# A change to a kernel

A Trainium2 kernel in Tile. Each change is traced through the code before it is run; then its result is given, and at the end why.

## The inputs

From the reference program:

~~~python
D_MODEL = 2048
BATCH = 1
SEQ = 256
DEPTH = 2
N_A_LAYERS = DEPTH // 2
N_B_LAYERS = DEPTH - N_A_LAYERS
NSA_HEADS = 16
NSA_KV_HEADS = 4
NSA_GROUP = NSA_HEADS // NSA_KV_HEADS
NSA_HEAD_DIM = D_MODEL // NSA_HEADS
CMP_BLOCK = 32
CMP_STRIDE = 16
CMP_HIDDEN = 4 * NSA_HEAD_DIM
SEL_BLOCK = 64
SEL_TOPK = 16
WINDOW = 512
FORCE_SCORE = 1.0e4
NSA_IN_COLS = NSA_HEADS * NSA_HEAD_DIM + 6 * NSA_KV_HEADS * NSA_HEAD_DIM + 3 * NSA_HEADS
DIFF_HEADS = 16
DIFF_KV_HEADS = 4
DIFF_GROUP = DIFF_HEADS // DIFF_KV_HEADS
DIFF_HEAD_DIM = D_MODEL // (2 * DIFF_HEADS)
DIFF_KV_COLS = DIFF_KV_HEADS * 2 * DIFF_HEAD_DIM * 2
D_FF = 4 * D_MODEL
ROPE_THETA = 500000.0
ROPE_FRACTION = 4
Q_BLOCK = 128
NORM_EPS = 1e-6
kernel_name = "yoco_nsa_diffattn_hybrid"
_drawn_inputs = setup_inputs
def setup_inputs(seed: int = 0) -> dict:
    key = jax.random.key(seed)
    ks = jax.random.split(key, 20)
    f32 = jnp.float32
    nrm = lambda k, shape, s: jax.random.normal(k, shape, f32) * s
    dk, d = NSA_HEAD_DIM, DIFF_HEAD_DIM
    return {
        "x": nrm(ks[0], (BATCH, SEQ, D_MODEL), 1.0),
        "attn_norm_g": 1.0 + nrm(ks[1], (DEPTH, D_MODEL), 0.02),
        "mlp_norm_g": 1.0 + nrm(ks[2], (DEPTH, D_MODEL), 0.02),
        "final_norm_g": 1.0 + nrm(ks[3], (D_MODEL,), 0.02),
        "nsa_w_in": nrm(ks[4], (N_A_LAYERS, D_MODEL, NSA_IN_COLS), D_MODEL ** -0.5),
        "nsa_cmp_pos": nrm(ks[5], (N_A_LAYERS, 2, CMP_BLOCK, dk), 0.1),
        "nsa_cmp_w1": nrm(ks[6], (N_A_LAYERS, 2, CMP_BLOCK * dk, CMP_HIDDEN), (CMP_BLOCK * dk) ** -0.5),
        "nsa_cmp_w2": nrm(ks[7], (N_A_LAYERS, 2, CMP_HIDDEN, dk), CMP_HIDDEN ** -0.5),
        "nsa_w_out": nrm(ks[8], (N_A_LAYERS, D_MODEL, D_MODEL), D_MODEL ** -0.5),
        "kv_norm_g": 1.0 + nrm(ks[9], (D_MODEL,), 0.02),
        "kv_w_shared": nrm(ks[10], (D_MODEL, DIFF_KV_COLS), D_MODEL ** -0.5),
        "diff_w_q": nrm(ks[11], (N_B_LAYERS, D_MODEL, 2 * DIFF_HEADS * d), D_MODEL ** -0.5),
        "diff_lambda": nrm(ks[12], (N_B_LAYERS, 4, d), 0.1),
        "diff_subln_g": 1.0 + nrm(ks[13], (N_B_LAYERS, 2 * d), 0.02),
        "diff_w_out": nrm(ks[14], (N_B_LAYERS, DIFF_HEADS * 2 * d, D_MODEL), D_MODEL ** -0.5),
        "mlp_w_up": nrm(ks[15], (DEPTH, D_MODEL, D_FF), D_MODEL ** -0.5),
        "mlp_w_down": nrm(ks[16], (DEPTH, D_FF, D_MODEL), D_FF ** -0.5),
    }
def setup_inputs(seed=0):
    import zlib
    import numpy as np
    out = dict(_drawn_inputs(seed))
    spreads = {}
    factors = {'attn_norm_g': 6.256, 'final_norm_g': 2.935, 'kv_norm_g': 6.159, 'diff_subln_g': 7.152}
    for name, (base, spread) in spreads.items():
        noise = np.random.default_rng([zlib.crc32(name.encode()), seed]).standard_normal(out[name].shape)
        drawn = base * np.exp(spread * noise) if base else spread * noise
        out[name] = __import__('jax').numpy.asarray(drawn.astype(out[name].dtype))
    for name, factor in factors.items():
        out[name] = (out[name] * factor).astype(out[name].dtype)
    return out
~~~

## The kernel

This version passes the check below. Parts that the changes do not touch are left out, as marked.

~~~python
import heapq
import math
from contextlib import ExitStack
import concourse.bass as bass
import concourse.tile as tile
from concourse import mybir
from concourse._compat import with_exitstack
F32 = mybir.dt.float32
F32R = mybir.dt.float32r
AF = mybir.ActivationFunctionType
ALU = mybir.AluOpType
AX = mybir.AxisListType
P = 128
S = 256
D = 2048
NH = 16
DFF = 8192
# ... lines 18 to 24 stand in the diff
    ctx: ExitStack,
    tc: tile.TileContext,
    x_in: bass.AP,
    attn_norm_g: bass.AP,
    mlp_norm_g: bass.AP,
    final_norm_g: bass.AP,
    nsa_w_in: bass.AP,
    nsa_cmp_pos: bass.AP,
    nsa_cmp_w1: bass.AP,
    nsa_cmp_w2: bass.AP,
    nsa_w_out: bass.AP,
    kv_norm_g: bass.AP,
    kv_w_shared: bass.AP,
    diff_w_q: bass.AP,
    diff_lambda: bass.AP,
    diff_subln_g: bass.AP,
    diff_w_out: bass.AP,
    mlp_w_up: bass.AP,
    mlp_w_down: bass.AP,
    consts: bass.AP,
    out: bass.AP,
):
    nc = tc.nc
    cp = ctx.enter_context(tc.tile_pool(name="cp", bufs=1))
    sb = ctx.enter_context(tc.tile_pool(name="sb", bufs=2))
    pp = ctx.enter_context(tc.tile_pool(name="pp", bufs=2, space=bass.MemoryType.PSUM))
    uid = [0]
# ... lines 52 to 63 stand in the diff
    tasks = []
    seq = [0]
    class Task:
        def __init__(self, gen):
            self.gen = gen
            self.done = False
    def put(task, delay):
        seq[0] += 1
        heapq.heappush(tasks, (clock[0] + delay, seq[0], task))
    def spawn(gen, delay=0.0):
        task = Task(gen)
        put(task, delay)
        return task
    def step():
        _, _, task = heapq.heappop(tasks)
        try:
            put(task, next(task.gen))
        except StopIteration:
            task.done = True
    def tick():
        while tasks and tasks[0][0] <= clock[0]:
            step()
    def drain(*todo):
        for task in todo:
            while not task.done:
                clock[0] = max(clock[0], tasks[0][0])
                step()
    class Slots:
        def __init__(self, n):
            self.n = n
        def take(self):
            while self.n == 0:
                yield 0.3
            self.n -= 1
# ... lines 98 to 106 stand in the diff
    def mm3(o, lh, ll, rh, rl, start, stop):
        mm(o, lh, rh, start, False)
        mm(o, lh, rl, False, False)
        mm(o, ll, rh, False, stop)
    def split(h, l, src, scale=None):
        if scale is None:
            nc.scalar.activation(h, src, AF.Copy)
            nc.vector.tensor_tensor(l, src, h.bitcast(F32), ALU.subtract)
# ... lines 115 to 120 stand in the diff
    vmask = cst[:, 384:448]
    cosA = cst[:, 448:512].rearrange("p (t r) -> p t r", t=2)
    sinA = cst[:, 512:576].rearrange("p (t r) -> p t r", t=2)
# ... lines 124 to 153 stand in the diff
            plan.append(w[r * 512:(r + 1) * 512, c0:c0 + 512])
    win = nsa_w_in[0]
    for c in (4, 5):
        add_units(win, range(4), c * 512)
    order_c = [(6, 0, 0), (7, 0, 4), (8, 1, 0), (9, 1, 4)]
    for c, j, u0 in order_c:
        for u in range(4):
            add_units(win, [u], c * 512)
            add_units(nsa_cmp_w1[0, j], [u0 + u], 0)
# ... lines 163 to 170 stand in the diff
        for G in range(4):
            for c in range(4):
                add_units(mlp_w_up[layer], range(4), G * 2048 + c * 512)
            for c in range(4):
                add_units(mlp_w_down[layer], range(4 * G, 4 * G + 4), c * 512)
    mlp_plan(0)
    for c in range(2):
        add_units(kv_w_shared, range(4), c * 512)
    for c in range(4):
        add_units(diff_w_q[0], range(4), c * 512)
    for c, g in out_order():
        add_units(diff_w_out[0], [g], c * 512)
    mlp_plan(1)
    raws = {}
    units = {}
    pos = dict(raw=0, split=0, use=0)
    def issue_raw():
        i = pos["raw"]
        if i >= len(plan):
            return
        pos["raw"] += 1
        hv = []
        for hf in range(2):
            r = T([P, 2, 512], "raw")
            nc.sync.dma_start(r, plan[i][hf * 256:(hf + 1) * 256].rearrange("(k p) c -> p k c", p=P))
            hv.append(r)
        raws[i] = hv
    def issue_split():
        i = pos["split"]
        if i >= len(plan):
            return
        pos["split"] += 1
        us = []
        for r in raws.pop(i):
            h = T([P, 2, 512], "wh", F32R)
            l = T([P, 2, 512], "wl", F32R)
            split(h, l, r)
            us.append((h, l))
        units[i] = us
    def advance():
        with tc.high_priority():
            while pos["raw"] < min(len(plan), pos["use"] + 4):
                issue_raw()
            while pos["split"] < min(len(plan), pos["use"] + 2):
                issue_split()
    def next_unit():
        advance()
        i = pos["use"]
        pos["use"] += 1
        return units.pop(i)
    def unit_mm(us, ps, lhs, start, stop):
        for kk in range(4):
            wh, wl = us[kk // 2]
            h, l = lhs(kk)
            for t in range(2):
                ts = slice(t * P, (t + 1) * P)
                mm3(ps[t], h[:, ts], l[:, ts], wh[:, kk % 2, :], wl[:, kk % 2, :],
                    start and kk == 0, stop and kk == 3)
            tick()
    def new_stats():
        return T([P, 2, 4], "ss"), T([P, 2], "rs")
    def stat_chunk(ss, c):
        for t in range(2):
            junk = T([P, 512], "sa")
            nc.scalar.activation(junk, x[c][:, t, :], AF.Square, accum_out=ss[:, t, c:c + 1])
    def finish_stats(ss, rs):
        nc.vector.tensor_reduce(rs, ss, AX.X, ALU.add)
        nc.vector.tensor_scalar(rs, rs, 1.0 / D, EPS, ALU.mult, ALU.add)
        nc.gpsimd.tensor_tensor(rs, rs, lnh, ALU.pow)
    def xt_chunk(c, sets):
        for pr in range(2):
            if pr:
                yield 0.8
            tp = PT("tp")
            for kk in range(2):
                k = pr * 2 + kk
                for t in range(2):
                    transpose(tp[:, kk * 256 + t * P:kk * 256 + (t + 1) * P],
                                        x[c][:, t, k * P:(k + 1) * P], ident)
            for gf, th, tl in sets:
                for kk in range(2):
                    k = c * 4 + pr * 2 + kk
                    split(th[:, k, :], tl[:, k, :], tp[:, kk * 256:(kk + 1) * 256], gf(k))
    def new_xt():
        return T([P, 16, 256], "big", F32R), T([P, 16, 256], "big", F32R)
    def rope(dst, src, n, rot, ct, stb):
        h = rot // 2
        sv = src.rearrange("p t (n d) -> p t n d", n=n)
        dv = dst.rearrange("p t (n d) -> p t n d", n=n)
        b = T([P, 2, n, rot], "rb")
        for t in range(2):
            nc.gpsimd.tensor_tensor(b[:, t, :, 0:h], sv[:, t, :, h:rot],
                                    stb[:, t, None, 0:h].to_broadcast([P, n, h]), ALU.mult)
            nc.gpsimd.tensor_tensor(b[:, t, :, h:rot], sv[:, t, :, 0:h],
                                    stb[:, t, None, h:rot].to_broadcast([P, n, h]), ALU.mult)
        rv = dv[:, :, :, 0:rot]
        nc.gpsimd.tensor_tensor(rv, sv[:, :, :, 0:rot], ct[:, :, None, :].to_broadcast([P, 2, n, rot]), ALU.mult)
        nc.gpsimd.tensor_tensor(rv, rv, b, ALU.add)
    def evac_tok(ps, rs):
        o = T([P, 2, 512], "q")
# ... lines 271 to 279 stand in the diff
            tp = PT("tp")
            for hh in range(2):
# ... lines 282 to 315 stand in the diff
        ps = [PT("acc"), PT("acc")]
        for u in range(4):
            if before is not None:
                drain(before[u])
                tick()
            unit_mm(next_unit(), ps, xlhs(xh, xl, 4 * u), u == 0, u == 3)
            if between is not None:
                between(u)
        return ps
    def make_X(tok, X, j):
        yield 2.0
        ya = [T([P, 16, 4, 15], "q") for _ in range(2)]
        for pr in range(2):
            if pr:
                yield 1.5
            tp = PT("tp")
            for hh in range(2):
                for t in range(2):
                    h = pr * 2 + hh
                    transpose(tp[:, hh * 256 + t * P:hh * 256 + (t + 1) * P],
                                        tok[:, t, h * P:(h + 1) * P], ident)
            tv = tp.rearrange("p (h q) -> p h q", h=2)
            for a in range(2):
                src = tv[:, :, 16 * a:16 * a + 240].rearrange("p h (n b) -> p b h n", b=16)
                pb = pcol[:, j * 32 + 16 * a:j * 32 + 16 * a + 16]
                nc.vector.tensor_tensor(ya[a][:, :, 2 * pr:2 * pr + 2, :], src,
                                        pb[:, :, None, None].to_broadcast([P, 16, 2, 15]), ALU.add)
# ... lines 343 to 348 stand in the diff
        if j == 0:
            for c in range(4):
                stat_chunk(ss, c)
            finish_stats(ss, rs)
            nc.vector.tensor_scalar(nrs, rs, -1.0, None, ALU.mult)
# ... lines 354 to 372 stand in the diff
        nc.gpsimd.dma_start(w2[j], nsa_cmp_w2[0, j].rearrange("(k p) d -> p k d", p=P))
    kch = cp.tile([P, P], F32R, name="kch")
    kcl = cp.tile([P, P], F32R, name="kcl")
    vch = cp.tile([P, 4, P], F32R, name="vch")
    vcl = cp.tile([P, 4, P], F32R, name="vcl")
    def cmp_units(j, cps, first):
        def f(u):
            drain(tX[j])
            us = next_unit()
            for kk in range(4):
                l = first * 4 + u * 4 + kk
                wh, wl = us[kk // 2]
                mm(cps[0:120, :], X[j][:, l, :], wh[:, kk % 2, :], l == 0, False)
                mm(cps[0:120, :], X[j][:, l, :], wl[:, kk % 2, :], False, l == 31)
                tick()
        return f
    def compress_tail(cps, j):
        hs = T([120, 512], "sa")
        nc.scalar.activation(hs, cps[0:120, :], AF.Copy)
        yield 1.5
        tp = PT("tp")
        for k in range(4):
            transpose(tp[:, k * 120:(k + 1) * 120], hs[:, k * P:(k + 1) * P],
                                ident[0:120, 0:120])
        tv = tp[:, 0:480].rearrange("p (k c) -> p k c", k=4)
        u = T([P, 4, 60], "pwh")
        v = T([P, 4, 60], "pwl")
        nc.scalar.activation(v, tv[:, :, 60:120], AF.Copy)
        nc.vector.tensor_tensor(u, tv[:, :, 0:60], v, ALU.add)
        nc.gpsimd.tensor_tensor(v, u, u, ALU.mult)
        nc.vector.tensor_scalar(v, v, 0.044715, 1.0, ALU.mult, ALU.add)
        nc.gpsimd.tensor_tensor(v, v, u, ALU.mult)
        nc.scalar.activation(v, v, AF.Tanh, scale=math.sqrt(2.0 / math.pi))
        nc.vector.tensor_scalar(v, v, 1.0, None, ALU.add)
        gel = T([P, 4, 4, 32], "psh")
        nc.vector.memset(gel, 0.0)
        nc.gpsimd.tensor_tensor(gel.rearrange("p k h n -> p (k h) n")[:, :, 0:15],
                                u.rearrange("p k (h n) -> p (k h) n", n=15),
                                v.rearrange("p k (h n) -> p (k h) n", n=15), ALU.mult)
        yield 8.0
        if j == 0:
            tp = PT("tp")
            for k in range(4):
                mm(tp[:, 0:128], w2[0][:, k, :], gel[:, k].rearrange("p h n -> p (h n)"), k == 0, k == 3)
            split(kch, kcl, tp[:, 0:128], half)
        else:
            tp = PT("tp")
            for h in range(4):
                gv = T([P, 4, 4, 32], "sa")
                nc.gpsimd.tensor_copy(gv, gel[:, :, h, None, :].to_broadcast([P, 4, 4, 32]))
                for k in range(4):
                    mm(tp[:, h * P:(h + 1) * P], gv[:, k].rearrange("p r n -> p (r n)"),
                       w2[1][:, k, :], k == 0, k == 3)
            split(vch.rearrange("p h d -> p (h d)"), vcl.rearrange("p h d -> p (h d)"), tp, half)
    half = cp.tile([P, 1], F32, name="half")
    nc.gpsimd.memset(half, 0.5)
    def project_k(ps, th, tl):
# ... lines 430 to 448 stand in the diff
    scA = 128 ** -0.5
    def nsa_head(hd, qr, qo):
        g, i = hd // 4, hd % 4
        yield from s_q.take()
        tp = PT("tp")
        for s_, src in ((0, qr), (2, qo)):
            for t in range(2):
                transpose(tp[:, (s_ + t) * P:(s_ + t + 1) * P], src[:, t, i * P:(i + 1) * P], ident)
        qh = T([P, 4, P], "qth", F32R)
        ql = T([P, 4, P], "qtl", F32R)
# ... lines 459 to 470 stand in the diff
        s_q.give()
        sA = T([P, 512], "sa")
# ... lines 473 to 485 stand in the diff
        nc.vector.tensor_scalar(mx, mx, -scA, None, ALU.mult)
        for ix, so, si, mk, _ in spec:
            nc.scalar.activation(so, so, AF.Exp, bias=mx[:, ix:ix + 1], scale=scA, accum_out=den[:, ix:ix + 1])
        nc.vector.tensor_scalar(den, den, 1e-30, None, ALU.max)
        nc.vector.reciprocal(den, den)
        dv = den.rearrange("p (t b) -> p t b", t=2)
        nc.vector.tensor_tensor(dv, dv, gates[:, :, hd * 3:hd * 3 + 3], ALU.mult)
        for ix, so, si, mk, _ in spec:
            nc.vector.tensor_scalar(so, so, den[:, ix:ix + 1], None, ALU.mult)
        yield WAIT_S
        yield from s_p.take()
# ... lines 497 to 503 stand in the diff
                transpose(tp[:, s_ * P:(s_ + 1) * P], src, ident)
            ph = T([P, 512], ("psh", "pwh")[br], F32R)
            pl = T([P, 512], ("psl", "pwl")[br], F32R)
            split(ph, pl, tp)
            pts.append((ph, pl))
        s_s.give()
        yield WAIT_P
        o = PT("tp")
# ... lines 512 to 522 stand in the diff
    def heads(fn, g, space, *args):
        while len(line) < 4 * g:
            yield 0.5
        for i in range(4):
            line.append(spawn(fn(g * 4 + i, *args)))
            yield space
    for g in range(4):
# ... lines 530 to 580 stand in the diff
    box = {}
    def sets_mlp(layer):
        def f():
            if "xt" not in box:
                box["xt"] = new_xt()
            return [(lambda k: g_mlp(layer, k), box["xt"][0], box["xt"][1])]
        return f
    done = out_proj(oth, otl, sets_mlp(0), ss)
    finish_stats(ss, rs2)
    mxh, mxl = box.pop("xt")
    ssd, rsd = new_stats()
    def hook0(c):
        if "kv" not in box:
            box["kv"] = new_xt()
            box["dq"] = new_xt()
        xts.append(spawn(xt_chunk(c, [(g_kv, *box["kv"]), (lambda k: g_attn(1, k), *box["dq"])]), 2.5))
        stat_chunk(ssd, c)
    xts = []
    mlp(0, mxh, mxl, rs2, hook0, done)
    finish_stats(ssd, rsd)
    lamt = T([P, 256], "sbt")
    nc.gpsimd.dma_start(lamt, diff_lambda.rearrange("b f d -> b (f d)").to_broadcast([P, 256]))
    lv = lamt.rearrange("p (a b d) -> p a b d", a=2, b=2)
    lp = T([P, 2, 64], "pwl")
    nc.vector.tensor_tensor(lp, lv[:, :, 0, :], lv[:, :, 1, :], ALU.mult)
    lam2 = cp.tile([P, 2], F32, name="lam2")
    nlam = cp.tile([P, 1], F32, name="nlam")
    nc.vector.tensor_reduce(lam2, lp, AX.X, ALU.add)
    nc.scalar.activation(lam2, lam2, AF.Exp)
    nc.vector.tensor_tensor(nlam, lam2[:, 1:2], lam2[:, 0:1], ALU.subtract)
    nc.vector.tensor_scalar(nlam, nlam, -LAMBDA_INIT, None, ALU.add)
    kxh, kxl = box.pop("kv")
    dxh, dxl = box.pop("dq")
# ... lines 614 to 623 stand in the diff
        g, i = hd // 4, hd % 4
        yield from s_q.take()
        tp = PT("tp")
        for t in range(2):
            transpose(tp[:, t * P:(t + 1) * P], qr[:, t, i * P:(i + 1) * P], ident)
        qh = T([P, 2, P], "qth", F32R)
        ql = T([P, 2, P], "qtl", F32R)
        split(qh.rearrange("p a q -> p (a q)"), ql.rearrange("p a q -> p (a q)"), tp[:, 0:256])
        yield WAIT_Q
        yield from s_s.take()
        e = []
        mx = T([P, 4], "mx")
# ... lines 636 to 642 stand in the diff
            e.append(s_)
            for lo, hi, mk, t in ((0, 256, cmask, 1), (256, 384, cmask[:, 128:256], 0)):
                ix = t * 2 + cc
                nc.vector.tensor_tensor_reduce(s_[:, lo:hi], A[:, lo:hi], mk, 1.0, FLOOR, ALU.add, ALU.max,
                                               mx[:, ix:ix + 1])
        s_q.give()
        nc.vector.tensor_scalar(mx, mx, -scB, None, ALU.mult)
        for cc in range(2):
            for lo, hi, t in ((0, 256, 1), (256, 384, 0)):
                ix = t * 2 + cc
                nc.scalar.activation(e[cc][:, lo:hi], e[cc][:, lo:hi], AF.Exp, bias=mx[:, ix:ix + 1], scale=scB,
                                     accum_out=den[:, ix:ix + 1])
        nc.vector.tensor_scalar(den, den, 1e-30, None, ALU.max)
        nc.vector.reciprocal(den, den)
        dn = den.rearrange("p (t c) -> p t c", c=2)
        nc.vector.tensor_scalar(dn[:, :, 1], dn[:, :, 1], nlam, None, ALU.mult)
        for lo, hi, t in ((0, 256, 1), (256, 384, 0)):
            nc.vector.tensor_scalar(e[1][:, lo:hi], e[1][:, lo:hi], den[:, t * 2 + 1:t * 2 + 2], None, ALU.mult)
            nc.vector.scalar_tensor_tensor(e[0][:, lo:hi], e[0][:, lo:hi], den[:, t * 2:t * 2 + 1],
                                           e[1][:, lo:hi], ALU.mult, ALU.add)
        yield WAIT_D
        yield from s_p.take()
        tp = PT("tp")
        for s_, lo in ((0, 256), (1, 0), (2, 128)):
            transpose(tp[:, s_ * P:(s_ + 1) * P], e[0][:, lo:lo + 128], ident)
        ph = T([P, 384], "psh", F32R)
        pl = T([P, 384], "psl", F32R)
        split(ph, pl, tp[:, 0:384])
        s_s.give()
        yield WAIT_P
        yield from s_o.take()
        o = PT("tp")
        ds = slice(g * P, (g + 1) * P)
        mm3(o[:, 0:128], ph[:, 0:128], pl[:, 0:128], dvh[:, 0, ds], dvl[:, 0, ds], True, True)
        mm3(o[:, 128:256], ph[:, 128:256], pl[:, 128:256], dvh[:, 0, ds], dvl[:, 0, ds], True, False)
        mm3(o[:, 128:256], ph[:, 256:384], pl[:, 256:384], dvh[:, 1, ds], dvl[:, 1, ds], False, True)
        s_p.give()
        sq = T([P, 2], "sq")
        for t in range(2):
            junk = T([P, P], "pwh")
            nc.scalar.activation(junk, o[:, t * P:(t + 1) * P], AF.Square, accum_out=sq[:, t:t + 1])
        nc.vector.tensor_scalar(sq, sq, 1.0 / 128, EPS, ALU.mult, ALU.add)
        nc.gpsimd.tensor_tensor(sq, sq, lnh, ALU.pow)
        ob = T([P, 2, P], "pwl")
        for t in range(2):
            nc.vector.tensor_scalar(ob[:, t, :], o[:, t * P:(t + 1) * P], sq[:, t:t + 1], None, ALU.mult)
        yield WAIT_O
        tp = PT("tp")
        for t in range(2):
            transpose(tp[:, t * P:(t + 1) * P], ob[:, t, :], ident)
        s_o.give()
        split(oth[:, hd, :], otl[:, hd, :], tp[:, 0:256], gsub)
    for g in range(4):
        ps = proj(dxh, dxl)
        qr = evac_tok(ps, rsd)
# ... lines 698 to 704 stand in the diff
    mxh, mxl = box.pop("xt")
    ssf, rsf = new_stats()
    fg = T([P, D], "big")
    nc.gpsimd.dma_start(fg, final_norm_g.rearrange("(o c) -> o c", o=1).to_broadcast([P, D]))
    xg = T([P, 4, 2, 512], "big")
    def hookf(c):
        stat_chunk(ssf, c)
        for t in range(2):
            nc.gpsimd.tensor_tensor(xg[:, c, t, :], x[c][:, t, :], fg[:, c * 512:(c + 1) * 512], ALU.mult)
    mlp(1, mxh, mxl, rs3, hookf, done)
    finish_stats(ssf, rsf)
    ov = out[0].rearrange("(t p) c -> p t c", p=P)
    for c in range(4):
        for t in range(2):
            nc.vector.tensor_scalar(xg[:, c, t, :], xg[:, c, t, :], rsf[:, t:t + 1], None, ALU.mult)
        nc.sync.dma_start(ov[:, :, c * 512:(c + 1) * 512], xg[:, c])
_INS = ['x', 'attn_norm_g', 'mlp_norm_g', 'final_norm_g', 'nsa_w_in', 'nsa_cmp_pos', 'nsa_cmp_w1',
        'nsa_cmp_w2', 'nsa_w_out', 'kv_norm_g', 'kv_w_shared', 'diff_w_q', 'diff_lambda',
        'diff_subln_g', 'diff_w_out', 'mlp_w_up', 'mlp_w_down']
_OUTS = [((1, 256, 2048), 'float32')]
def _consts():
    import numpy as np
    c = np.zeros((128, 640), np.float32)
    p = np.arange(128)
    c[:, 0:128] = np.eye(128, dtype=np.float32)
    c[:, 256:384] = np.where(p[None, :] <= p[:, None], 0.0, NEG)
# ... lines 731 to 734 left out
    def tables(head_dim, o):
# ... lines 736 to 741 left out
        for t in range(2):
            r = slice(t * 128, (t + 1) * 128)
# ... lines 744 to 751 left out
def kernel(**inputs):
# ... lines 753 to 755 left out
    from concourse import mybir as _mybir
    from concourse.bass_utils import run_bass_kernel_spmd as _run
# ... lines 758 to 760 left out
    given["consts"] = _consts()
    for name, a in given.items():
        arrays[f"in_{name}_dram"] = a
        args.append(nc.dram_tensor(f"in_{name}_dram", a.shape, _mybir.dt.from_np(a.dtype), kind="ExternalInput").ap())
    for i, (shape, dtype) in enumerate(_OUTS):
        dt = _mybir.dt.from_np(_np.dtype(dtype))
        args.append(nc.dram_tensor(f"out_{i}_dram", shape, dt, kind="ExternalOutput").ap())
# ... lines 768 to 772 left out
~~~

## The check

Each version is built for the chip and then run in the instruction-level simulator with its race detector on. The run must end, and the outputs must be finite and agree with the reference within bounds. A version can fail by a data race, a semaphore race, a deadlock, NaN or inf, wrong values, a read of memory that it has not written, or a refusal by the build. The simulator fills memory that was never written with NaN and refuses most reads of bytes that still belong to an earlier tile. Tile gives a tile its slot at its first write; tiles of one tag take their slots in the order in which the code first writes them, while other ready work may be reordered; a deadlock over slots is found when the kernel is built. The race detector takes semaphore waits and drains, with what follows from them, as order. Queue order serves between TensorE's matmuls and transposes, except in the row-tile case below; on another engine it does not order a compute instruction's write after an earlier compute instruction's read, whatever the distance. It also counts as data races, when nothing orders them, two engines on one PSUM bank and 32-partition quadrant, reads included; two matmuls from different row tiles of one tiling mode into one bank and quadrant; and two Pool instructions in which different Q7 cores both read or both write the same 16 partitions, the cores being counted from each operand's start partition. A wait on an engine's compute instruction covers its earlier compute instructions. Most reads of SBUF or PSUM bytes last written under another tensor's name are refused, padding included.

## Change 1, to the kernel above

~~~diff
--- before.py
+++ after.py
@@ -18,7 +18,8 @@
 EPS = 1e-6
 NEG = -3.0e38
 FLOOR = -1.0e38
-WAIT_Q, WAIT_S, WAIT_P, WAIT_D, WAIT_O = 2.0, 9.0, 3.0, 7.0, 3.0
+WAIT_Q, WAIT_S, WAIT_P, WAIT_D, WAIT_O = 4.0, 10.5, 4.0, 9.0, 5.5
+SPACE_A, SPACE_B, DELAY_A, DELAY_B = 10.5, 11.5, 7.0, 6.0
 LAMBDA_INIT = 0.8 - 0.6 * math.exp(-0.3 * 1)
 @with_exitstack
 def kernel_body(
@@ -52,12 +53,12 @@
     def name(s):
         uid[0] += 1
         return f"{s}_{uid[0]}"
-    BUFS = dict(raw=4, wh=4, wl=4, big=4, kv=8, q=3, qth=2, qtl=2, sa=2, sbt=2,
+    BUFS = dict(raw=4, wh=4, wl=4, big=4, kv=4, q=3, qth=2, qtl=2, sa=2, sbt=2,
                 psh=1, psl=1, pwh=1, pwl=1,
                 ss=2, rs=2, rb=1, nrs=1, mx=3, den=3, sq=2)
     def T(shape, tag, dt=F32):
         return sb.tile(shape, dt, tag=tag, name=name(tag), bufs=BUFS[tag])
-    PB = dict(acc=4, sc=2, tp=2)
+    PB = dict(acc=4, tp=4)
     def PT(tag):
         return pp.tile([P, 512], F32, tag=tag, name=name(tag), bufs=PB[tag])
     clock = [0.0]
@@ -98,9 +99,9 @@
         def give(self):
             self.n += 1
     s_q, s_s, s_p, s_o = Slots(2), Slots(2), Slots(1), Slots(1)
-    def mm(o, l, r, start, stop):
-        nc.tensor.matmul(o, lhsT=l, rhs=r, start=start, stop=stop)
-        clock[0] += max(o.shape[-1], 64) / 2400.0
+    def mm(o, l, r, start, stop, shared=False):
+        nc.tensor.matmul(o, lhsT=l, rhs=r, start=start, stop=stop, skip_group_check=shared)
+        clock[0] += max(o.shape[-1], 256) / 2400.0
     def transpose(o, i, idn):
         nc.tensor.transpose(o, i, idn)
         clock[0] += 0.11
@@ -115,6 +116,7 @@
         else:
             nc.scalar.activation(h, src, AF.Copy, scale=scale)
             nc.vector.scalar_tensor_tensor(l, src, scale, h.bitcast(F32), ALU.mult, ALU.subtract)
+    ctx.enter_context(tc.manual_schedule(engines={mybir.EngineType.PE, mybir.EngineType.SP}))
     cst = cp.tile([P, 640], F32, name="cst")
     ident = cst[:, 0:128]
     cmask = cst[:, 128:384]
@@ -124,30 +126,31 @@
     cosB = cst[:, 576:608].rearrange("p (t r) -> p t r", t=2)
     sinB = cst[:, 608:640].rearrange("p (t r) -> p t r", t=2)
     nc.scalar.dma_start(ident, consts[:, 0:128])
-    nc.scalar.dma_start(cst[:, 128:640], consts[:, 128:640])
     x = [cp.tile([P, 2, 512], F32, name=f"x{c}") for c in range(4)]
     xv = x_in[0].rearrange("(t p) c -> p t c", p=P)
-    grow = T([P, P], "psh")
+    grow_a = T([32, P], "psh")
+    nc.scalar.dma_start(grow_a, attn_norm_g.rearrange("l (k p) -> (l k) p", p=P))
+    nc.scalar.dma_start(cst[:, 128:640], consts[:, 128:640])
+    grow = T([P, P], "psl")
     nc.vector.memset(grow, 0.0)
-    nc.gpsimd.dma_start(grow[0:32, :], attn_norm_g.rearrange("l (k p) -> (l k) p", p=P))
-    nc.gpsimd.dma_start(grow[32:64, :], mlp_norm_g.rearrange("l (k p) -> (l k) p", p=P))
-    nc.gpsimd.dma_start(grow[64:80, :], kv_norm_g.rearrange("(k p) -> k p", p=P))
-    nc.gpsimd.dma_start(grow[80:81, :], diff_subln_g)
+    nc.gpsimd.dma_start(grow[0:32, :], mlp_norm_g.rearrange("l (k p) -> (l k) p", p=P))
+    nc.gpsimd.dma_start(grow[32:48, :], kv_norm_g.rearrange("(k p) -> k p", p=P))
+    nc.gpsimd.dma_start(grow[48:49, :], diff_subln_g)
+    nc.gpsimd.dma_start(grow[64:128, :], nsa_cmp_pos[0].rearrange("j l d -> (j l) d"))
     gates = cp.tile([P, 2, 48], F32, name="gates")
-    gw = T([P, 16, 48], "q")
-    nc.gpsimd.dma_start(gw, nsa_w_in[0][:, 5120:5168].rearrange("(k p) c -> p k c", p=P))
-    prow = T([64, P], "psl")
-    nc.gpsimd.dma_start(prow, nsa_cmp_pos[0].rearrange("j l d -> (j l) d"))
-    gcol = cp.tile([P, P], F32, name="gcol")
-    pcol = cp.tile([P, 64], F32, name="pcol")
+    gcol = cp.tile([P, 32], F32, name="gcol")
+    gcol2 = cp.tile([P, P], F32, name="gcol2")
+    pcol = gcol2[:, 64:128]
     lnh = cp.tile([P, 2], F32, name="lnh")
     nc.gpsimd.memset(lnh, -0.5)
+    warm = cp.tile([P, 2], F32, name="warm")
+    nc.scalar.activation(warm, lnh, AF.Exp)
     def g_attn(layer, k):
         return gcol[:, layer * 16 + k:layer * 16 + k + 1]
     def g_mlp(layer, k):
-        return gcol[:, 32 + layer * 16 + k:33 + layer * 16 + k]
+        return gcol2[:, layer * 16 + k:layer * 16 + k + 1]
     def g_kv(k):
-        return gcol[:, 64 + k:65 + k]
+        return gcol2[:, 32 + k:33 + k]
     plan = []
     def add_units(w, rows, c0):
         for r in rows:
@@ -163,8 +166,10 @@
     for c in range(4):
         add_units(win, range(4), c * 512)
     def out_order():
-        return ([(c, g) for c in (0, 1) for g in range(3)] + [(0, 3), (1, 3)]
-                + [(c, g) for c in (2, 3) for g in range(4)])
+        return ([(c, g) for c in range(4) for g in range(2)] + [(2, 2), (3, 2), (0, 2), (1, 2)]
+                + [(c, 3) for c in range(4)])
+    OUT_FIRST = {(c, 0) for c in range(4)} | {(c, 2) for c in range(4)} | {(2, 3), (3, 3)}
+    OUT_LAST = {(c, 1) for c in range(4)} | {(2, 2), (3, 2)} | {(c, 3) for c in range(4)}
     for c, g in out_order():
         add_units(nsa_w_out[0], [g], c * 512)
     def mlp_plan(layer):
@@ -271,9 +276,7 @@
         for t in range(2):
             nc.scalar.activation(o[:, t, :], ps[t], AF.Copy, scale=rs[:, t:t + 1])
         return o
-    def new_kv():
-        return T([P, 4, 256], "kv", F32R), T([P, 4, 256], "kv", F32R)
-    def transpose_kv(src, th, tl):
+    def transpose_k(src, th, tl):
         for pr in range(2):
             if pr:
                 yield 0.8
@@ -282,34 +285,36 @@
                 for t in range(2):
                     h = pr * 2 + hh
                     transpose(tp[:, hh * 256 + t * P:hh * 256 + (t + 1) * P],
-                                        src[:, t, h * P:(h + 1) * P], ident)
-            split(th[:, 2 * pr:2 * pr + 2, :].rearrange("p h q -> p (h q)"),
-                  tl[:, 2 * pr:2 * pr + 2, :].rearrange("p h q -> p (h q)"), tp)
-        return th, tl
-    def split_v(ps, rs):
-        vh = T([P, 2, 512], "kv", F32R)
-        vl = T([P, 2, 512], "kv", F32R)
+                              src[:, t, h * P:(h + 1) * P], ident)
+            hs = slice(2 * pr, 2 * pr + 2)
+            split(th[:, hs], tl[:, hs], tp.rearrange("p (h t q) -> p h t q", h=2, t=2))
+    def split_v(ps, rs, vh, vl):
         for t in range(2):
             split(vh[:, t, :], vl[:, t, :], ps[t], rs[:, t:t + 1])
-        return vh, vl
-    ctx.enter_context(tc.manual_schedule(engines={mybir.EngineType.PE}))
-    for c in range(4):
-        nc.sync.dma_start(x[c], xv[:, :, c * 512:(c + 1) * 512])
-        if c < 2:
-            issue_raw()
+    def new_kv(*shape):
+        return T([P, *shape], "kv", F32R)
+    with tc.high_priority():
+        for c in range(4):
+            nc.sync.dma_start(x[c], xv[:, :, c * 512:(c + 1) * 512])
+            if c < 2:
+                issue_raw()
     tp = PT("tp")
-    transpose(tp[:, 0:128], grow, ident)
-    nc.vector.tensor_copy(gcol, tp[:, 0:128])
-    tp = PT("tp")
-    transpose(tp[:, 0:64], prow, ident[0:64, 0:64])
-    nc.vector.tensor_copy(pcol, tp[:, 0:64])
+    transpose(tp[:, 0:32], grow_a, ident[0:32, 0:32])
+    nc.vector.tensor_copy(gcol, tp[:, 0:32])
     gsub = cp.tile([P, 1], F32, name="gsub")
-    nc.vector.tensor_scalar(gsub, gcol[:, 80:81], 1.0 - LAMBDA_INIT, None, ALU.mult)
+    def late_columns():
+        tp = PT("tp")
+        transpose(tp[:, 0:128], grow, ident)
+        nc.vector.tensor_copy(gcol2, tp[:, 0:128])
+        nc.vector.tensor_scalar(gsub, gcol2[:, 48:49], 1.0 - LAMBDA_INIT, None, ALU.mult)
+        yield 0.0
     ss, rs = new_stats()
     xh, xl = new_xt()
     xts = [spawn(xt_chunk(c, [(lambda k: g_attn(0, k), xh, xl)]), 0.001 * c) for c in range(4)]
     drain(xts[0])
     nrs = T([P, 2], "nrs")
+    spawn(late_columns(), 10.0)
+    gw = T([P, 16, 48], "q")
     def xlhs(xh, xl, base):
         return lambda kk: (xh[:, base + kk, :], xl[:, base + kk, :])
     def proj(xh, xl, between=None, before=None):
@@ -343,6 +348,10 @@
         for a in range(2):
             split(X[:, 16 * a:16 * a + 16, 0:60], X[:, 16 * a:16 * a + 16, 60:120],
                   ya[a].rearrange("p b h n -> p b (h n)"))
+    def load_gw():
+        nc.sync.dma_start(gw, win[:, 5120:5168].rearrange("(k p) c -> p k c", p=P))
+        yield 0.0
+    spawn(load_gw(), 8.0)
     X, tX = [], []
     for j in range(2):
         ps = proj(xh, xl, before=None if j else xts)
@@ -354,19 +363,30 @@
         tok = evac_tok(ps, rs)
         X.append(T([P, 32, 120], "big", F32R))
         tX.append(spawn(make_X(tok, X[j], j)))
-    gwh = T([P, 16, 48], "wh", F32R)
-    gwl = T([P, 16, 48], "wl", F32R)
-    split(gwh, gwl, gw)
-    ps = [PT("acc"), PT("acc")]
-    for k in range(16):
-        for t in range(2):
-            ts = slice(t * P, (t + 1) * P)
-            mm3(ps[t][:, 0:48], xh[:, k, ts], xl[:, k, ts], gwh[:, k, :], gwl[:, k, :], k == 0, k == 15)
-        tick()
-    for t in range(2):
-        nc.scalar.activation(gates[:, t, :], ps[t][:, 0:48], AF.Exp, scale=nrs[:, t:t + 1])
-    nc.vector.tensor_scalar(gates, gates, 1.0, None, ALU.add)
-    nc.vector.reciprocal(gates, gates)
+    gwp = [T([P, 8, 96], tag, F32R) for tag in ("wh", "wl")]
+    for i in range(2):
+        split(gwp[i][:, :, 0:48], gwp[i][:, :, 48:96], gw[:, 8 * i:8 * i + 8, :])
+    def make_gates():
+        ps = PT("tp")
+        for k in range(16):
+            w = gwp[k // 8][:, k % 8, :]
+            mm(ps[0:96, 0:256], w, xh[:, k, :], k == 0, False)
+            mm(ps[0:96, 0:256], w, xl[:, k, :], False, k == 15)
+        z = T([96, 256], "psh")
+        nc.scalar.activation(z, ps[0:96, 0:256], AF.Copy)
+        yield 1.0
+        tp = PT("tp")
+        for t in range(2):
+            transpose(tp[:, t * 96:(t + 1) * 96], z[:, t * P:(t + 1) * P], ident[0:96, 0:96])
+        tv = tp[:, 0:192].rearrange("p (t c) -> p t c", t=2)
+        nc.scalar.activation(gates, tv[:, :, 48:96], AF.Copy)
+        nc.vector.tensor_tensor(gates, gates, tv[:, :, 0:48], ALU.add)
+        for t in range(2):
+            nc.scalar.activation(gates[:, t, :], gates[:, t, :], AF.Exp, scale=nrs[:, t:t + 1])
+        nc.vector.tensor_scalar(gates, gates, 1.0, None, ALU.add)
+        nc.vector.reciprocal(gates, gates)
+    tG = spawn(make_gates())
+    drain(tG)
     w2t = T([P, 2, 4, P], "q")
     w2 = [w2t[:, j] for j in range(2)]
     for j in range(2):
@@ -430,19 +450,17 @@
         t_ = evac_tok(ps, rs)
         rope(t_, t_, 4, 32, cosA, sinA)
         yield 6.0
-        yield from transpose_kv(t_, th, tl)
+        yield from transpose_k(t_, th, tl)
     ready = []
-    (ksh, ksl), (kwh, kwl) = new_kv(), new_kv()
-    for j, th, tl in ((0, ksh, ksl), (1, kwh, kwl)):
+    kkh, kkl = new_kv(4, 4, P), new_kv(4, 4, P)
+    vvh, vvl = new_kv(2, 2, 512), new_kv(2, 2, 512)
+    for j in range(2):
         cps = PT("acc")
         ps = proj(xh, xl, cmp_units(j, cps, 0))
-        ready.append(spawn(project_k(ps, th, tl)))
+        ready.append(spawn(project_k(ps, kkh[:, :, j::2, :], kkl[:, :, j::2, :])))
         tick()
         ps = proj(xh, xl, cmp_units(j, cps, 4))
-        if j == 0:
-            vsh, vsl = split_v(ps, rs)
-        else:
-            vwh, vwl = split_v(ps, rs)
+        split_v(ps, rs, vvh[:, j], vvl[:, j])
         ready.append(spawn(compress_tail(cps, j)))
         tick()
     oth, otl = T([P, 16, 256], "big", F32R), T([P, 16, 256], "big", F32R)
@@ -459,12 +477,10 @@
         split(qh.rearrange("p a q -> p (a q)"), ql.rearrange("p a q -> p (a q)"), tp)
         yield WAIT_Q
         yield from s_s.take()
-        A = PT("sc")
-        mm3(A[:, 0:256], qh[:, 3, :], ql[:, 3, :], ksh[:, g, :], ksl[:, g, :], True, True)
-        mm3(A[:, 256:512], qh[:, 3, :], ql[:, 3, :], kwh[:, g, :], kwl[:, g, :], True, True)
-        B = PT("sc")
-        mm3(B[:, 0:128], qh[:, 2, :], ql[:, 2, :], ksh[:, g, 0:128], ksl[:, g, 0:128], True, True)
-        mm3(B[:, 128:256], qh[:, 2, :], ql[:, 2, :], kwh[:, g, 0:128], kwl[:, g, 0:128], True, True)
+        A = PT("tp")
+        mm3(A, qh[:, 3, :], ql[:, 3, :], kkh[:, g], kkl[:, g], True, True)
+        B = PT("tp")
+        mm3(B[:, 0:256], qh[:, 2, :], ql[:, 2, :], kkh[:, g, 0:2], kkl[:, g, 0:2], True, True)
         n = slice(g * 32, (g + 1) * 32)
         mm3(B[:, 256:288], qh[:, 0, :], ql[:, 0, :], kch[:, n], kcl[:, n], True, True)
         mm3(B[:, 288:320], qh[:, 1, :], ql[:, 1, :], kch[:, n], kcl[:, n], True, True)
@@ -473,13 +489,16 @@
         sB = T([P, 320], "sbt")
         mx = T([P, 6], "mx")
         den = T([P, 6], "den")
+        sv = sA.rearrange("p (a q) -> p a q", a=4)
+        Av = A.rearrange("p (a q) -> p a q", a=4)
+        cm2 = cmask.rearrange("p (a q) -> p a q", a=2)
         spec = [
             (1, sB[:, 0:128], B[:, 0:128], cmask[:, 128:256], 1),
             (2, sB[:, 128:256], B[:, 128:256], cmask[:, 128:256], 2),
             (0, sB[:, 256:288], B[:, 256:288], vmask[:, 0:32], 0),
             (3, sB[:, 288:320], B[:, 288:320], vmask[:, 32:64], 0),
-            (4, sA[:, 0:256], A[:, 0:256], cmask, 1),
-            (5, sA[:, 256:512], A[:, 256:512], cmask, 2),
+            (4, sv[:, 0::2, :], Av[:, 0::2, :], cm2, 1),
+            (5, sv[:, 1::2, :], Av[:, 1::2, :], cm2, 2),
         ]
         for ix, so, si, mk, _ in spec:
             nc.vector.tensor_tensor_reduce(so, si, mk, 1.0, FLOOR, ALU.add, ALU.max, mx[:, ix:ix + 1])
@@ -497,7 +516,7 @@
         pts = []
         for br, srcs in enumerate((
             (sB[:, 0:128], sA[:, 0:128], sB[:, 160:288], sB[:, 192:320]),
-            (sB[:, 128:256], sA[:, 256:384], sA[:, 384:512], sA[:, 128:256]),
+            (sB[:, 128:256], sA[:, 128:256], sA[:, 384:512], sA[:, 256:384]),
         )):
             tp = PT("tp")
             for s_, src in enumerate(srcs):
@@ -512,11 +531,11 @@
         ds = slice(g * P, (g + 1) * P)
         cr = slice(96, 128)
         (ph, pl), (wph, wpl) = pts
-        mm3(o[:, 0:256], vsh[:, 0, ds], vsl[:, 0, ds], ph[:, 0:256], pl[:, 0:256], True, False)
+        mm3(o[:, 0:256], vvh[:, 0, 0, ds], vvl[:, 0, 0, ds], ph[:, 0:256], pl[:, 0:256], True, False)
         mm3(o[:, 0:256], vch[cr, g, :], vcl[cr, g, :], ph[cr, 256:512], pl[cr, 256:512], False, False)
-        mm3(o[:, 0:256], vwh[:, 0, ds], vwl[:, 0, ds], wph[:, 0:256], wpl[:, 0:256], False, False)
-        mm3(o[:, 128:256], vwh[:, 1, ds], vwl[:, 1, ds], wph[:, 256:384], wpl[:, 256:384], False, False)
-        mm3(o[:, 128:256], vsh[:, 1, ds], vsl[:, 1, ds], wph[:, 384:512], wpl[:, 384:512], False, True)
+        mm3(o[:, 0:256], vvh[:, 1, 0, ds], vvl[:, 1, 0, ds], wph[:, 0:256], wpl[:, 0:256], False, False)
+        mm3(o[:, 128:256], vvh[:, 1, 1, ds], vvl[:, 1, 1, ds], wph[:, 256:384], wpl[:, 256:384], False, False)
+        mm3(o[:, 128:256], vvh[:, 0, 1, ds], vvl[:, 0, 1, ds], wph[:, 384:512], wpl[:, 384:512], False, True)
         s_p.give()
         split(oth[:, hd, :], otl[:, hd, :], o[:, 0:256])
     line = []
@@ -530,51 +549,74 @@
         ps = proj(xh, xl)
         qr = evac_tok(ps, rs)
         qo = T([P, 2, 512], "q")
-        nc.gpsimd.tensor_copy(qo.rearrange("p t (n d) -> p (t n) d", d=128)[:, :, 32:128],
-                              qr.rearrange("p t (n d) -> p (t n) d", d=128)[:, :, 32:128])
+        for t in range(2):
+            nc.scalar.activation(qo[:, t].rearrange("p (n d) -> p n d", d=128)[:, :, 32:128],
+                                 ps[t].rearrange("p (n d) -> p n d", d=128)[:, :, 32:128],
+                                 AF.Copy, scale=rs[:, t:t + 1])
         rope(qo, qr, 4, 32, cosA, sinA)
         if g == 0:
             drain(*ready)
-        spawn(heads(nsa_head, g, 8.0, qr, qo), 7.0)
+        spawn(heads(nsa_head, g, SPACE_A, qr, qo), DELAY_A)
     def out_proj(oth, otl, sets, ss):
+        done = []
         pss = {}
-        done = []
         for c, g in out_order():
-            if (c, g) == (0, 3):
-                while len(line) < NH:
-                    clock[0] = max(clock[0], tasks[0][0])
-                    step()
-                drain(*line)
-                line.clear()
-            if c not in pss:
+            while len(line) < 4 * g + 4:
+                clock[0] = max(clock[0], tasks[0][0])
+                step()
+            drain(*line[4 * g:4 * g + 4])
+            if (c, g) in OUT_FIRST:
                 pss[c] = [PT("acc"), PT("acc")]
-            first = g == 0
-            unit_mm(next_unit(), pss[c], xlhs(oth, otl, 4 * g), first, g == 3)
+            ps = pss[c]
+            unit_mm(next_unit(), ps, xlhs(oth, otl, 4 * g), (c, g) in OUT_FIRST, (c, g) in OUT_LAST)
+            if (c, g) in OUT_LAST:
+                for t in range(2):
+                    nc.vector.tensor_tensor(x[c][:, t, :], x[c][:, t, :], ps[t], ALU.add)
             if g == 3:
-                for t in range(2):
-                    nc.vector.tensor_tensor(x[c][:, t, :], x[c][:, t, :], pss[c][t], ALU.add)
                 done.append(spawn(xt_chunk(c, sets()), 2.5))
                 stat_chunk(ss, c)
+        line.clear()
         return done
+    def up_unit(us, ps, xh, xl, k0):
+        for kk in range(4):
+            wh, wl = us[kk // 2]
+            h, l = xh[:, k0 + kk, :], xl[:, k0 + kk, :]
+            for b in range(4):
+                o = ps[b // 2][:, (b % 2) * 256:(b % 2 + 1) * 256]
+                bs = slice(b * P, (b + 1) * P)
+                sh, sl = wh[:, kk % 2, bs], wl[:, kk % 2, bs]
+                first, last = k0 + kk == 0, k0 + kk == 15
+                mm(o, sh, h, first and b % 2 == 0, False, True)
+                mm(o, sh, l, False, False, True)
+                mm(o, sl, h, False, last and b % 2 == 1, True)
+            tick()
     def mlp(layer, xh, xl, rs, last_hook, before):
+        r2 = T([P, 2], "nrs")
+        nc.vector.tensor_tensor(r2, rs, rs, ALU.mult)
         for G in range(4):
             hid = []
             for c in range(4):
-                ps = proj(xh, xl, before=before if G == 0 and c == 0 else None)
-                tok = T([P, 2, 512], "q")
-                for t in range(2):
-                    nc.scalar.activation(tok[:, t, :], ps[t], AF.Relu, scale=rs[:, t:t + 1])
-                    nc.gpsimd.tensor_tensor(tok[:, t, :], tok[:, t, :], tok[:, t, :], ALU.mult)
-                h = new_kv()
-                hid.append((h, spawn(transpose_kv(tok, *h), 5.0)))
+                ps = [PT("acc"), PT("acc")]
+                for u in range(4):
+                    if G == 0 and c == 0:
+                        drain(before[u])
+                        tick()
+                    up_unit(next_unit(), ps, xh, xl, 4 * u)
+                r = T([P, 2, 512], "q")
+                h = new_kv(2, 2, 512)
+                for i in range(2):
+                    nc.scalar.activation(r[:, i, :], ps[i], AF.Relu)
+                    nc.scalar.activation(h[:, 0, i, :], r[:, i, :], AF.Square)
+                    nc.gpsimd.tensor_tensor(r[:, i, :], r[:, i, :], r[:, i, :], ALU.mult)
+                    nc.vector.tensor_tensor(h[:, 1, i, :], r[:, i, :], h[:, 0, i, :].bitcast(F32), ALU.subtract)
+                hid.append(h.rearrange("p s i (b q) -> p s (i b) q", b=2))
             for c in range(4):
                 ps = [PT("acc"), PT("acc")]
                 for u in range(4):
-                    h, task = hid[u]
-                    drain(task)
-                    unit_mm(next_unit(), ps, xlhs(*h, 0), u == 0, u == 3)
+                    unit_mm(next_unit(), ps, xlhs(hid[u][:, 0], hid[u][:, 1], 0), u == 0, u == 3)
                 for t in range(2):
-                    nc.vector.tensor_tensor(x[c][:, t, :], x[c][:, t, :], ps[t], ALU.add)
+                    nc.vector.scalar_tensor_tensor(x[c][:, t, :], ps[t], r2[:, t:t + 1], x[c][:, t, :],
+                                                   ALU.mult, ALU.add)
                 if G == 3:
                     last_hook(c)
     ss, rs2 = new_stats()
@@ -614,10 +656,12 @@
     ps = proj(kxh, kxl, before=xts)
     t_ = evac_tok(ps, rsd)
     rope(t_, t_, 8, 16, cosB, sinB)
-    dkh, dkl = new_kv()
-    ready = [spawn(transpose_kv(t_, dkh, dkl), 6.0)]
+    dk, dv = new_kv(2, 4, 2, P), new_kv(2, 2, 512)
+    ready = [spawn(transpose_k(t_, dk[:, 0], dk[:, 1]), 6.0)]
+    dkh, dkl = (dk[:, i].rearrange("p h t q -> p h (t q)") for i in range(2))
     ps = proj(kxh, kxl)
-    dvh, dvl = split_v(ps, rsd)
+    dvh, dvl = dv[:, 0], dv[:, 1]
+    split_v(ps, rsd, dvh, dvl)
     oth, otl = T([P, 16, 256], "big", F32R), T([P, 16, 256], "big", F32R)
     scB = 64 ** -0.5
     def diff_head(hd, qr):
@@ -636,7 +680,7 @@
         den = T([P, 4], "den")
         for cc in range(2):
             r = slice(cc * 64, cc * 64 + 64)
-            A = PT("sc")
+            A = PT("tp")
             mm3(A[:, 0:256], qh[r, 1, :], ql[r, 1, :], dkh[r, g, :], dkl[r, g, :], True, True)
             mm3(A[:, 256:384], qh[r, 0, :], ql[r, 0, :], dkh[r, g, 0:128], dkl[r, g, 0:128], True, True)
             s_ = T([P, 384], ("sa", "sbt")[cc])
@@ -698,7 +742,7 @@
         rope(qr, qr, 8, 16, cosB, sinB)
         if g == 0:
             drain(*ready)
-        spawn(heads(diff_head, g, 6.0, qr), 5.0)
+        spawn(heads(diff_head, g, SPACE_B, qr), DELAY_B)
     ss, rs3 = new_stats()
     done = out_proj(oth, otl, sets_mlp(1), ss)
     finish_stats(ss, rs3)
~~~

### Trace

1. Hunks in order.
   - Wait constants change; `SPACE_*` and `DELAY_*` are new.
   - `kv` goes from 8 slots to 4. PSUM becomes `acc=4, tp=4`, with no `sc`.
   - `mm` gains `shared`. `manual_schedule` moves up and adds SP.
   - The gain rows split into `grow_a`/`gcol` and `grow`/`gcol2`; `pcol` becomes a slice of `gcol2`.
   - `out_order` changes, with `OUT_FIRST` and `OUT_LAST`.
   - `transpose_k` and `split_v` write into joint tiles.
   - `gw` is loaded by a task on sync. Gates are computed transposed.
   - Keys and values are merged in `kkh`, `kkl`, `vvh`, `vvl`; the `A` columns are reordered.
   - `qo` is copied from PSUM by ScalarE.
   - MLP up produces transposed hidden units, with `r2` applied after down.
   - Layer B gets `dk` and `dv`.

2. Space. Eight `kv` slots of 4 KiB (`[P,4,256]`) become four of 8 KiB (`[P,4,4,128]`, `[P,2,2,512]`): 32 KiB both times. PSUM is 4+4 banks, eight in all. `gcol`+`gcol2` take 640 bytes against 768. `gwp` rows are 8*96*4 = 3072 bytes, inside the 4096-byte `wh` slot.

3. Are all `gcol2` bytes defined? The memset covers `grow`; the DMAs fill rows 0-31, 32-47, 48 and 64-127. After the transpose, `g_mlp` reads columns 0-31, `g_kv` 32-47, `gsub` 48, and `pcol` 64-127 with index j*32+l. The task is spawned with delay 10. One `proj` costs 96*512/2400 = 20.5 clock units, so it runs before `make_X` first reads `pcol`. Closed by the heap order.

4. SP in code order. `advance` issues raws two units ahead of their splits, while `raw=4` holds two units. The next raw DMA waits for a split, which runs on ScalarE and VectorE and needs only `wh` and `wl` slots freed by earlier TensorE work. `load_gw` sits in that queue, but `gw` is first read after both projections, and the raws ahead of it depend on no later TensorE instruction. No cycle.

5. Gates. `gwp[i][:, :, 0:48]` and `48:96` hold the high and low parts. The 96-column stationary operand multiplies `xh` and `xl`, giving rows 0-47 and 48-95. After the transpose, `gates = tv[48:96] + tv[0:48]`, then Exp with scale `nrs`, plus one, reciprocal. The first matmul has start, k=15 has stop. `z` takes the single `psh` slot after `grow_a`; `gel` comes later. The sums match the old three products plus low times low.

6. Slots of `q` early on: `gw`, `tok`, `ya[0]` fill three. `ya[1]` waits for `tok`, freed by the pr=1 transposes, which need another `tp` bank and not `ya[1]`. In the second pass, `tok`, two `ya`, then `w2t` may be written before the pr=1 transposes in code; those need no new `q` slot, so `tok` frees.

7. Keys. `kkh[:, :, j::2, :]` puts blocks at a = 2t+j: ks0, kw0, ks1, kw1. `A` holds that order, and `sv[:, 0::2]` and `1::2` pick selected and window blocks against `cm2`. `B[:, 0:256]` is ks0, kw0. The transposes take `sA[:, 128:256]` (kw0), `384:512` (kw1), `256:384` (ks1), multiplied by `vv[:,1,0]`, `[:,1,1]` and `[:,0,1]`. All match. The rhs `kkh[:, g]` is [P,4,128] against a flat 512-column output: equal counts, contiguous. Whether the builder wants equal rank is not printed; the operand itself is legal.

8. `qo` now holds `acc` banks: a possible slot cycle? `q=3`: for g=1, `qr0`, `qo0`, `qr1` fill it, so `qo1` waits for head 3's transposes, and its two `acc` banks stay held. Proj g=2 uses the other pair. Proj g=3 needs g=1's pair. With T0 the first spawn, heads 0-3 start near 7.6, 18.9, 30.2, 41.5 (10.5 plus tick delay). Proj g=3 starts past T0+60. Head 3 is already emitted, so TensorE order is safe.

9. The tightest trip is the end. `qo3` needs `qr2` or `qo2`, freed by head 11's transposes; unit (1,0) of `out_proj` opens a new pair while g=3's banks may still be held, though (0,1) has closed (0,0)'s pair by then. Heads 4 and 8 start right after 3 and 7, so head 11 starts near T0+111. Before (1,0), TensorE has 3*20.5 + 2*5.1 = 71.7 of projection plus about 47 of heads (4.5 each), near T0+119. Head 11 is emitted first, by about 8 units. For (0,0), `qo2` needs head 7, near 76. No cycle.

10. `tp` shared by scores. At most two heads hold `s_s`, matching `sa=2` and `sbt=2`, so `A` and `B` always evacuate; `ph` waits only on earlier TensorE work under `s_p`. `tp` banks thus free in TensorE order.

11. `out_order`: (c,0),(c,1) for four c; (2,2),(3,2),(0,2),(1,2); then (c,3). `OUT_FIRST`/`OUT_LAST` give groups {0,1},{2,3} for c=0,1 and {0,1},{2},{3} for c=2,3. At (1,2) four banks are open; (2,3) opens after (0,3) and (1,3) close. Each closure adds to `x`, and statistics follow g=3. Weights are planned from the same list.

12. Up matmuls share banks. For k=0, b=0 has start, clearing the bank's bits; b=1 has no start. The Trainium skill's PSUM page states that a matmul without `first_mm` overwrites where the bit is clear, and that one start per shared bank with disjoint columns is sound. b=1 issues after b=0, so no bits are cleared later. The final stop is on the odd half, the bank's last matmul.

13. Hidden layout. Bank i holds blocks 2i, 2i+1 of 256 tokens; `(i b)` gives block kk, matching down rows kk*128+p. relu(rs*z)^2 = rs^2*relu(z)^2 for positive rs, and `r2` is per token in the down output. The in-place Pool multiply follows Square's read by a tracked dependency. Four `kv` tiles per G: the next G's first write waits for the last down reads, earlier on TensorE.

14. `scalar_tensor_tensor` with `ps[t]` takes one PSUM tensor and SBUF `x`: legal. `nrs` (one slot) is last read in the drained gates task before `r2`. In layer B, `dk` and `dv` need two `kv` slots after the hidden tiles release; `dkh` flattens (t q) contiguously.

15. Weighing. No certain fault was found. The riskiest new access is ScalarE's `qo` read of `ps[t]`, holding `acc` banks across `q` slots; the spawn timing through `DELAY_A` and `SPACE_A` closes it with some margin. Next are the shared up banks, closed by `first and b % 2 == 0`. The forecast is a pass, with residual doubt on operand rank and slot order.

Verdict before the run: it passes the check (chance of passing: 82 in 100).

### Result

The version passed the check.

## Why change 1 passed

A near version read memory that it had not written, or went out of bounds:

~~~text
RuntimeError: Attempt to read data for sbuf tensor big_328_1612 (id: 313) accessed memory that's potentially conflicting with
  - big_64_368 (line 60, id: 68)
~~~

From that version to this one:

~~~diff
--- before.py
+++ after.py
@@ -167,5 +167,8 @@
         add_units(win, range(4), c * 512)
     def out_order():
-        return [(c, g) for c in range(4) for g in range(3)] + [(c, 3) for c in range(4)]
+        return ([(c, g) for c in range(4) for g in range(2)] + [(2, 2), (3, 2), (0, 2), (1, 2)]
+                + [(c, 3) for c in range(4)])
+    OUT_FIRST = {(c, 0) for c in range(4)} | {(c, 2) for c in range(4)} | {(2, 3), (3, 3)}
+    OUT_LAST = {(c, 1) for c in range(4)} | {(2, 2), (3, 2)} | {(c, 3) for c in range(4)}
     for c, g in out_order():
         add_units(nsa_w_out[0], [g], c * 512)
@@ -557,15 +560,15 @@
     def out_proj(oth, otl, sets, ss):
         done = []
+        pss = {}
         for c, g in out_order():
-            if (c, g) == (0, 3):
-                while len(line) < NH:
-                    clock[0] = max(clock[0], tasks[0][0])
-                    step()
-                drain(*line)
-                line.clear()
-            if g in (0, 3):
-                ps = [PT("acc"), PT("acc")]
-            unit_mm(next_unit(), ps, xlhs(oth, otl, 4 * g), g in (0, 3), g in (2, 3))
-            if g in (2, 3):
+            while len(line) < 4 * g + 4:
+                clock[0] = max(clock[0], tasks[0][0])
+                step()
+            drain(*line[4 * g:4 * g + 4])
+            if (c, g) in OUT_FIRST:
+                pss[c] = [PT("acc"), PT("acc")]
+            ps = pss[c]
+            unit_mm(next_unit(), ps, xlhs(oth, otl, 4 * g), (c, g) in OUT_FIRST, (c, g) in OUT_LAST)
+            if (c, g) in OUT_LAST:
                 for t in range(2):
                     nc.vector.tensor_tensor(x[c][:, t, :], x[c][:, t, :], ps[t], ALU.add)
@@ -573,4 +576,5 @@
                 done.append(spawn(xt_chunk(c, sets()), 2.5))
                 stat_chunk(ss, c)
+        line.clear()
         return done
     def up_unit(us, ps, xh, xl, k0):
~~~

The easiest place to break is the output projection, which reads `oth` and `otl` group by group while heads are still being emitted by the clocked scheduler. Group 2's columns are written only by the final `split(oth[:, hd, :], ...)` of heads 8 to 11. Before every unit the passing version runs `while len(line) < 4 * g + 4` and `drain(*line[4 * g:4 * g + 4])`, so those splits precede `unit_mm` in program order and Tile can add the semaphores.

The near version drained only at `(c, g) == (0, 3)`, yet its order reached (0, 2) as the third unit. By the trace's clock that is about T0+119. Head 11 starts near T0+111 and waits 4.0 + 10.5 + 4.0 = 18.5 more, so its split comes after the read in the code. The bytes then still belong to an earlier `big` tile, as the message says of `big_328_1612` and `big_64_368`. That these are `oth` or `otl` and, say, `X` is likely; the message names no instruction.

The kernel before change 1 also drained only at (0, 3). Its protection was pacing: spacing 8.0 and waits of 2.0, 9.0 and 3.0. The deciding rule is the stated check: most reads of bytes still belonging to an earlier tile are refused.

On a chip. No chip run of this version is shown, and a pass in the simulator leaves that open.

The trace in hindsight. The forecast was right, but the decisive line was never tested. Step 11 replayed `out_order`, banks and weights without asking whether `oth` was written before each unit, and never quoted `drain(*line[4 * g:4 * g + 4])`. Step 9 had the needed times, head 11 near T0+111 against T0+119, but used them only for the slots of `q` and the banks of `acc`. Steps 8, 9 and 15 rest on estimated clock times. The pass settles the doubts on the rank of `kkh[:, g]` and on slot order as far as build and simulator go.

To carry over. When a consumer is reordered among tasks emitted by a modelled clock, check for each consumed group that an explicit drain of its producers precedes the read, not merely that the delays happen to suffice.
